# A change to a kernel

A Trainium2 kernel in raw Bass. Each change is traced through the code before it is run; then its result is given, and at the end why.

## The inputs

From the reference program:

~~~python
D_MODEL = 1024
BATCH = 1
SEQ = 512
DEPTH = 2
PLE_DIM = 256
A_HEADS = 8
A_HEAD_DIM = 64
IDX_HEADS = 4
IDX_DIM = 64
TOPK_MAX = 256
B_HEADS = 8
B_NOPE = 64
B_ROPE = 32
B_V = 64
Q_LORA = 384
KV_LORA = 256
C_CH = 512
CONV_W = 31
N_BRANCH = 3
BRANCH_W = 512
FF = (8 * D_MODEL + 3 * 256 - 1) // (3 * 256) * 256
ROPE_THETA = 10000.0
Q_BLOCK = 128
LN_EPS = 1e-5
RMS_EPS = 1e-6
ALPHA = (2 * DEPTH) ** 0.25
OUT_SCALE = (8 * DEPTH) ** -0.25
IN_SIZES = (A_HEADS * A_HEAD_DIM, A_HEAD_DIM, A_HEAD_DIM,
            IDX_HEADS * IDX_DIM, IDX_DIM, IDX_HEADS,
            Q_LORA, KV_LORA, B_ROPE,
            2 * C_CH,
            N_BRANCH * D_MODEL)
IN_SPLITS = tuple(int(v) for v in np.cumsum(IN_SIZES)[:-1])
N_IN = int(sum(IN_SIZES))
kernel_name = "hybrid_dsa_mla_conformer_deepnorm"
_drawn_inputs = setup_inputs
def setup_inputs(seed: int = 0) -> dict:
    key = jax.random.key(seed)
    ks = jax.random.split(key, 24)
    f32 = jnp.float32
    nrm = lambda k, shp, sc: jax.random.normal(k, shp, f32) * sc
    L, D = DEPTH, D_MODEL
    offset = jax.random.randint(ks[2], (BATCH, 1), 0, SEQ, dtype=jnp.int32)
    return {
        "x": nrm(ks[0], (BATCH, SEQ, D), 1.0),
        "p": nrm(ks[1], (DEPTH, BATCH, SEQ, PLE_DIM), 1.0),
        "positions": offset + jnp.arange(SEQ, dtype=jnp.int32)[None, :],
        "w_in": nrm(ks[3], (L, D, N_IN), D ** -0.5),
        "b_gate": nrm(ks[4], (L, N_BRANCH, D), 0.02),
        "q_norm_g": 1.0 + nrm(ks[5], (L, Q_LORA), 0.02),
        "w_uq": nrm(ks[6], (L, Q_LORA, B_HEADS * (B_NOPE + B_ROPE)), Q_LORA ** -0.5),
        "kv_norm_g": 1.0 + nrm(ks[7], (L, KV_LORA), 0.02),
        "w_ukv": nrm(ks[8], (L, KV_LORA, B_HEADS * (B_NOPE + B_V)), KV_LORA ** -0.5),
        "conv_w": nrm(ks[9], (L, CONV_W, C_CH), CONV_W ** -0.5),
        "conv_b": nrm(ks[10], (L, C_CH), 0.02),
        "conv_ln_g": 1.0 + nrm(ks[11], (L, C_CH), 0.02),
        "conv_ln_b": nrm(ks[12], (L, C_CH), 0.02),
        "w_branch": nrm(ks[13], (L, N_BRANCH, BRANCH_W, D), BRANCH_W ** -0.5 * OUT_SCALE),
        "w_out": nrm(ks[14], (L, D, D), D ** -0.5 * OUT_SCALE),
        "ln1_g": 1.0 + nrm(ks[15], (L, D), 0.02),
        "ln1_b": nrm(ks[16], (L, D), 0.02),
        "w_ffn_in": nrm(ks[17], (L, D, 2 * FF), D ** -0.5),
        "w_ffn_out": nrm(ks[18], (L, FF, D), FF ** -0.5 * OUT_SCALE),
        "w_ple_gate": nrm(ks[19], (L, D, D), D ** -0.5),
        "w_ple_proj": nrm(ks[20], (L, PLE_DIM, D), PLE_DIM ** -0.5 * OUT_SCALE),
        "ln2_g": 1.0 + nrm(ks[21], (L, D), 0.02),
        "ln2_b": nrm(ks[22], (L, D), 0.02),
    }
def setup_inputs(seed=0):
    import zlib
    import numpy as np
    out = dict(_drawn_inputs(seed))
    spreads = {}
    factors = {'b_gate': 8.0,
     'q_norm_g': 8.0,
     'w_uq': 3.286,
     'kv_norm_g': 8.0,
     'conv_b': 8.0,
     'conv_ln_g': 8.0,
     'conv_ln_b': 8.0}
    for name, (base, spread) in spreads.items():
        noise = np.random.default_rng([zlib.crc32(name.encode()), seed]).standard_normal(out[name].shape)
        drawn = base * np.exp(spread * noise) if base else spread * noise
        out[name] = __import__('jax').numpy.asarray(drawn.astype(out[name].dtype))
    for name, factor in factors.items():
        out[name] = (out[name] * factor).astype(out[name].dtype)
    return out
~~~

## The kernel

This version passes the check below. Parts that the changes do not touch are left out, as marked.

~~~python
from contextlib import ExitStack
import numpy as np
import concourse.bass as bass
from concourse import mybir
ALU = mybir.AluOpType
ACT = mybir.ActivationFunctionType
F32 = mybir.dt.float32
F32R = mybir.dt.float32r
I32 = mybir.dt.int32
P = 128
D = 1024
S = 512
L = 2
NT = S // P
DK = D // P
# ... lines 16 to 19 left out
BH, BN, BR, BV = 8, 64, 32, 64
# ... lines 21 to 24 left out
FF = (8 * D + 3 * 256 - 1) // (3 * 256) * 256
FK = FF // P
# ... lines 27 to 37 left out
C_CKV = C_CQ + QL
C_KR = C_CKV + KVL
# ... lines 40 to 45 left out
TOKEN_GROUPS = [("idx", 452, 2, 4), ("cq", 416, 2, 4), ("ckv", 256, 4, 2), ("qa", 512, 2, 4)]
TOKEN_GROUPS += [("uq", 384, 2, 2)] * 2 + [("ukv", 512, 2, 1)] * 2
GROUP_K = {"idx": DK, "cq": DK, "ckv": DK, "qa": DK, "uq": QL // P, "ukv": KVL // P}
# ... lines 49 to 52 left out
T_GATE = T_U + 6 + 4
# ... lines 54 to 57 left out
T_PG = T_PP + 4
T_FI = T_PG + DK
T_FO = T_FI + 2 * FK
PARTS = -(-FK // DK)
TILES = T_FO + PARTS * DK
assert TILES % 4 == 0
TILE = 1024
LEAD = 3
WS = 4
# ... lines 67 to 75 left out
START = 1
# ... lines 77 to 119 left out
    for slot in range(SLOTS):
# ... lines 121 to 125 left out
        if slot in PREP:
# ... lines 127 to 131 left out
        if slot in PREP and PREP[slot][0] == "B":
# ... lines 133 to 155 left out
    if mixer == "B":
        return 4 * n - 5 if n >= 2 else None
    return UNITS // 2 + 8 * (n - 2) + 7 if n >= 2 else 4 * (BH - 2 + n) + 3
# ... lines 159 to 165 stand in the diff
HT = TILE // 2
RING = 2 * WS
KH = DK // 2
FFN_UNITS = []
for _j in range(NS):
    FFN_UNITS += [("a11", _j), ("s3", _j)] + ([("s4", _j - 1)] if _j else [])
    FFN_UNITS += [("s2", _j), ("a12", _j), ("a22", _j), ("s1", _j)]
FFN_UNITS.append(("s4", NS - 1))
UNIT_AT = {u: i for i, u in enumerate(FFN_UNITS)}
NU = len(FFN_UNITS)
LOW_UNITS = [u for u in FFN_UNITS if u[0] not in ("a11", "a12", "a22")]
LOW_UNIT_AT = {u: i for i, u in enumerate(LOW_UNITS)}
# ... lines 178 to 187 stand in the diff
            dve.append((i - 4 + 0.5, ("low", i)))
    for j in range(NS):
        at = {kind: UNIT_AT[(kind, j)] for kind in PRODUCT}
        act += [(at["a11"] + 1, ("m1", j)), (at["s3"] + 1, ("m7", j)), (at["s2"] + 1, ("u2", j)),
                (at["a12"] + 2, ("th first", j)), (at["a22"] + 3, ("high first", j)), (at["s4"] + 1, ("th second", j)),
                (at["s4"] + 3, ("high second", j))]
        dve += [(at["a12"] + 1, ("c11", j)), (at["a22"] + 1, ("c21", j)), (at["s1"] + 1, ("c22", j)),
                (at["a22"] + 2, ("product first", j)), (at["a22"] + 4, ("low first", j)),
                (at["s4"] + 2, ("product second", j)), (at["s4"] + 4, ("low second", j)),
# ... lines 197 to 206 stand in the diff
    if t < T_FI + 2 * NS:
        return T_FI // 2 + (t - T_FI) // 4 + 1
    return T_FI // 2 + NS // 2 + (t - T_FI - 2 * NS) // 2 + 1
RAWS = raw_count(TILES - 1)
# ... lines 211 to 231 left out
        self.engine, self.semaphore, self.base, self.n = engine, semaphore, 0, 0
# ... lines 233 to 241 left out
def build(nc, x_t, ple_t, pos, freq, weights, params, out):
    with ExitStack() as ctx:
        BASE = 2176
        def sb(name, offset, shape, dt=F32):
            return nc.alloc_sbuf_tensor_at("sb_" + name, shape, dt, offset=BASE + offset)
        def sem(name):
            return ctx.enter_context(nc.semaphore(name))
        xh = sb("xh", 0, [P, DK, S], F32R)
        xl = sb("xl", 16384, [P, DK, S], F32R)
        wraw = sb("wraw", 32768, [P, 2, TILE])
        wh = sb("wh", 40960, [P, WS, TILE], F32R)
        wl = sb("wl", 57344, [P, WS, TILE], F32R)
# ... lines 254 to 261 left out
        A0 = 84480
# ... lines 263 to 309 left out
        hh = sb("hh", A0 + 0, [P, FK, S], F32R)
        hl = sb("hl", A0 + 45056, [P, FK, S], F32R)
        u = sb("u", A0 + 90112, [P, DK, S])
        pp = sb("pp", A0 + 61440, [P, DK, S])
        th = sb("th", 78336, [P, 2, S])
        th_half, up_half = [[th[:, i, HALF * c:HALF * c + HALF] for c in range(2)] for i in range(2)]
        t_raw = sb("t_raw", A0 + 8192, [P, 4, KH, HALF])
# ... lines 317 to 324 stand in the diff
        sq = [sb("sq0", A0 + 55296, [P, 2, S]), sb("sq1", A0 + 110592, [P, 2, S])]
        psums = small[:, 0:8]
        rinv = small[:, 30:32]
# ... lines 328 to 338 left out
        psum = ctx.enter_context(nc.psum_tensor("banks", [P, 8, 512], F32))
        raw_loaded = [sem("raw_loaded0"), sem("raw_loaded1")]
        hi_ready, lo_ready, tile_used = sem("hi_ready"), sem("lo_ready"), sem("tile_used")
# ... lines 342 to 380 left out
        p_high, p_low, pp_out, ple_th, h_done, ffn_th, ffn_s, ffn_high = (
            sem("p_high"), sem("p_low"), sem("pp_out"), sem("ple_th"), sem("h_done"), sem("ffn_th"), sem("ffn_s"),
            sem("ffn_high"))
        raw2_loaded = [sem("raw2_loaded0"), sem("raw2_loaded1")]
        x_raw = sem("x_raw")
# ... lines 386 to 392 stand in the diff
            sem("th_first"), sem("th_second"), sem("product_first"), sem("product_second"), sem("high_first"),
            sem("high_second"))
        vec = sem("vec")
# ... lines 396 to 401 left out
            return (ga, gb)[g][:, j] if g < 2 else gc[j // 4][:, j % 4]
        def conv(j):
            return hconv[:, j, CW - 1:CW - 1 + S]
# ... lines 405 to 419 stand in the diff
        @block.sync
        def _(sp):
            for t in range(2):
                sp.dma_start(wraw[:, t, :], weights[t]).then_inc(raw_loaded[t], 16)
# ... lines 424 to 426 left out
            def load(t, tile):
                sp.wait_ge(lo_ready, tile - 1)
                sp.dma_start(wraw[:, t, :], weights[bass.ds(tile, 1)].rearrange("a p n -> (a p) n")).then_inc(
                    raw_loaded[t], 16)
            def load_block(j, c, layer, tile):
                sp.wait_ge(lo_ready, tile - 3)
                loaded = (raw_loaded, raw2_loaded)[j % 2][c]
                sp.dma_start(raw_tile(j, c), weights[bass.ds(tile, 1)].rearrange("a p n -> (a p) n")).then_inc(loaded, 16)
            for layer in range(L):
                first = layer * TILES
                with sp.Fori(first // 2 + (layer == 0), (first + T_FI) // 2 + 1) as m:
# ... lines 438 to 442 left out
                with sp.Fori((first + T_FI) // 2 + NS + 1, (first + TILES) // 2) as m:
# ... lines 444 to 450 left out
        def _(pool):
# ... lines 452 to 458 left out
            nc.gpsimd.affine_select(out=ident[:], in_=ident[:], compare_op=ALU.not_equal, fill=1.0, base=0,
                                    pattern=[[-1, P]], channel_multiplier=1).then_inc(consts_ready, 1)
            nc.gpsimd.affine_select(out=causal[:, S - P:S], in_=causal[:, S - P:S], compare_op=ALU.is_ge, fill=NEG,
# ... lines 462 to 468 stand in the diff
                                    ALU.subtract).then_inc(lo_ready, 1)
            for k in range(1, WS):
                low(k, 0)
            def tiles(layer, a, b):
                with pool.Fori(layer * TILES // WS + a // WS, layer * TILES // WS + b // WS) as i:
                    for k in range(WS):
                        low(k, i * WS)
# ... lines 476 to 491 left out
            for layer in range(L):
# ... lines 493 to 531 left out
                tiles(layer, T_OUT, T_FI)
                for _, (what, n) in FFN_POOL:
                    kind, j = FFN_UNITS[n]
                    pool.wait_ge(unit_high, layer * NU + (n + 1))
                    if kind != "a11":
# ... lines 537 to 543 stand in the diff
                nc.gpsimd.tensor_tensor(u[:, j], u[:, j], sq[1][:, 0], ALU.subtract).then_inc(centered_out, 1)
            pool.wait_ge(scale_copied, 1)
            for k, j in enumerate(POOL_OUT):
# ... lines 547 to 552 left out
        for g, (name, ncol, nk, tiles) in enumerate(TOKEN_GROUPS):
            col[g] = sum(n for gg, (nm, n, _, _) in enumerate(TOKEN_GROUPS) if gg < g and nm == name)
            for k in range(tiles):
# ... lines 556 to 561 left out
        def _(act):
# ... lines 563 to 565 left out
            for s in (ssq_ready, warmed):
                act.sem_inc(s, START)
            act.wait_ge(consts_ready, 4)
# ... lines 569 to 577 stand in the diff
            def attention(layer, first):
                units, turns = layer * UNITS, layer * TURNS
                def arrived(kind, n, part=""):
                    act.wait_ge(turned, turns + (TURN_AT[(kind, n, part)] + 1))
                def rope_keys():
                    arrived("rope", 0)
                    bank = BANK_AT[("rope", 0, "")]
                    nc.scalar.activation(k_h[BN:BQ, 0, :], psum[BN:BQ, bank, :], ACT.Copy).then_inc(rope_high, 1)
                    nc.scalar.activation(k_h[BN:BQ, 1, :], psum[BN:BQ, bank, :], ACT.Copy).then_inc(turn_out, 1)
                def prepare(which):
# ... lines 588 to 593 left out
                    if mixer == "A":
                        nc.scalar.activation(q_h[0:AD, n % 2, :], psum[0:AD, bank, :], ACT.Copy)
                        nc.scalar.activation(q_l[AD:P, n % 2, :], psum[AD:P, bank, :], ACT.Copy).then_inc(turn_out, 1)
                    else:
                        nc.scalar.activation(q_h[0:BQ, n % 2, :], psum[0:BQ, bank, :], ACT.Copy).then_inc(turn_out, 1)
                def prepare_keys(which):
# ... lines 600 to 602 left out
                    nc.scalar.activation(k_h[0:BN, n % 2, :], psum[0:BN, bank, :], ACT.Copy).then_inc(turn_out, 1)
                    nc.scalar.activation(ukv_r[:, :, n * P:n * P + BN], ukv[:, :, n * P + BN:n * P + P],
                                         ACT.Copy).then_inc(v_high, 1)
# ... lines 606 to 611 left out
                def probabilities(n):
                    p = pbuf[:, n % 3, 0:width(n % NT)]
                    act.wait_ge(rinv_ready, units + (n + 1))
                    nc.scalar.activation(p, p, ACT.Copy, scale=rinv[:, n % 2:n % 2 + 1]).then_inc(prob_ready, 1)
                def turned_probabilities(n):
# ... lines 617 to 622 left out
                    nc.scalar.activation(dst, src, ACT.Copy).then_inc(turn_out, 1)
                def value_part(m):
# ... lines 625 to 628 left out
                    nc.scalar.activation(low_part[own, m % 2, :], psum[other, BANK_AT[("value", m, "")], 0:256],
                                         ACT.Copy).then_inc(part_out, 1)
                for kind, n in STEPS:
# ... lines 632 to 652 left out
                    if kind == "slot" and n == KA_SLOT:
                        nc.scalar.activation(ka_h[:], ka_t[:], ACT.Copy).then_inc(ka_high, 1)
                        nc.scalar.activation(idx_r[:, :, G_VA - AD:G_VA], h_idx[:, :, G_VA:G_VA + AD],
                                             ACT.Copy).then_inc(va_high, 1)
                    if kind == "slot" and n in Y_SPLIT:
# ... lines 658 to 661 left out
                        nc.scalar.activation(yh[1][:, c], yb[:, c], ACT.Copy).then_inc(y_high, 1)
# ... lines 663 to 672 left out
            def deviation(layer, n):
                act.wait_ge(warmed, layer * 2 + (n + 1 + START))
# ... lines 675 to 696 left out
            for layer in range(L):
                first = layer * TILES
                for kind, n in FRONT:
                    if kind == "first half":
                        continue
                    if kind == "tile":
# ... lines 703 to 714 left out
                        if n in tile_group:
                            g, k = tile_group[n]
                            name, ncol, _, tiles = TOKEN_GROUPS[g]
# ... lines 718 to 734 left out
                        if n in (7, 9):
                            src, c, nn = (h_cq, QL, 0) if n == 7 else (h_ckv, KVL, NT)
                            for b in range(NT):
                                act.wait_ge(group_out, layer * OUTS + (8 if n == 7 else 12))
                                act.wait_ge(ssq_ready, layer * 8 + (nn + b + START))
# ... lines 740 to 744 left out
                    else:
                        bank = n % 4
                        act.wait_ge(scratch_ready, layer * SCRATCH + (n + 1))
                        if n < 4:
                            dst = (qi_t[:, 0], qi_t[:, 1], ki_t[:], ka_t[:])[n]
                            nc.scalar.activation(dst, psum[:, bank, :], ACT.Copy).then_inc(scratch_act, 1)
# ... lines 751 to 763 left out
                for c in range(4):
                    nc.scalar.activation(yh[0][:, c], ya[:, c], ACT.Copy).then_inc(y_high, 1)
# ... lines 766 to 768 left out
                def swish(j):
# ... lines 770 to 774 left out
                    if j >= 1:
                        act.wait_ge(y2_ready, layer * CK + j)
                        nc.scalar.activation(yh[2][:, j - 1], conv(j - 1), ACT.Copy, scale=0.5).then_inc(y_high, 1)
                for q in range(12):
# ... lines 779 to 786 left out
                    if q >= 8:
                        for c in range(2):
                            n = 2 * (q - 8) + c
                            act.wait_ge(merged, layer * DK + (n + 1))
                            nc.scalar.activation(mh[:, n], gb[:, n], ACT.Copy, scale=0.5).then_inc(merged_high, 1)
                act.wait_ge(ple_loaded, layer * 16 + 16)
                act.wait_ge(tile_used, first + (T_OUT + START))
                nc.scalar.activation(ph[:], praw[:], ACT.Copy).then_inc(p_high, 1)
# ... lines 795 to 811 left out
                def embedding_out(q):
                    act.wait_ge(tile_used, first + (T_PP + q + 1 + START))
# ... lines 814 to 816 left out
                for j in range(DK):
                    norm_high(layer, 0, j)
                    if j % 2 == 0:
                        embedding_out(j // 2)
                        if j < 6:
                            high(T_PP + j // 2 + 1 + LEAD, first)
                def ffn(what, n):
                    at = layer * NS
                    used = layer * NU + 1
                    if what == "high":
                        kind, j = FFN_UNITS[n]
                        if n < RING:
                            act.wait_ge(tile_used, first + (T_FI - WS + n // 2 + 1 + START))
                        else:
                            act.wait_ge(unit_used, used + (n - RING))
                        if kind in ("a11", "a12", "a22"):
                            c = 0 if kind == "a12" else 1
                            if j % 2:
# ... lines 835 to 847 stand in the diff
                    elif what == "m1":
                        act.wait_ge(unit_used, used + UNIT_AT[("a11", n)])
                        if at + n > 0:
                            act.wait_ge(c11_ready, at + n)
                        nc.scalar.activation(m1[:], psum[:, A_BANK[n % 2], 0:HALF], ACT.Copy).then_inc(m1_copied, 1)
                    elif what == "m7":
                        act.wait_ge(unit_used, used + UNIT_AT[("s3", n)])
                        if at + n > 0:
                            act.wait_ge(c22_ready, at + n)
                        nc.scalar.activation(m7[:], psum[:, E_BANK, 0:HALF], ACT.Copy).then_inc(m7_copied, 1)
                    elif what == "u2":
                        act.wait_ge(unit_used, used + UNIT_AT[("s2", n)])
                        if at + n > 0:
                            act.wait_ge(c21_ready, at + n)
                        nc.scalar.activation(u2[:], psum[:, A_BANK[n % 2], 0:HALF], ACT.Copy).then_inc(u2_copied, 1)
                    elif what == "th first":
                        act.wait_ge(c11_ready, at + (n + 1))
                        nc.scalar.activation(th_half[0], psum[:, G_BANK, 0:HALF], ACT.Tanh,
                                             scale=0.5).then_inc(th_first, 1)
                    elif what == "high first":
                        act.wait_ge(product_first, at + (n + 1))
                        nc.scalar.activation(hh[:, n, 0:HALF], psum[:, G_BANK, 0:HALF], ACT.Copy,
                                             scale=-0.5).then_inc(high_first, 1)
                    elif what == "th second":
                        act.wait_ge(unit_used, used + UNIT_AT[("s4", n)])
                        nc.scalar.activation(th_half[1], psum[:, A_BANK[n % 2], 0:HALF], ACT.Tanh,
                                             scale=0.5).then_inc(th_second, 1)
                    elif what == "high second":
                        act.wait_ge(product_second, at + (n + 1))
                        nc.scalar.activation(hh[:, n, HALF:S], psum[:, A_BANK[n % 2], 0:HALF], ACT.Copy,
# ... lines 878 to 884 stand in the diff
                    if k == 0:
                        for j in range(DK):
                            act.wait_ge(x_ready, layer * 16 + (DK + j + 1))
                            nc.scalar.activation(u[:, j], u[:, j], ACT.Identity, bias=column("l1b", j)).then_inc(x_raw, 1)
                    if k == DK - 2:
                        for n in range(WS):
                            ffn("high", n)
                    gate(T_PG + k, first, PG_BANK[k], psum[:, PG_BANK[k], :], 0.0, ple_th)
                    if 1 <= k < 5:
                        act.wait_ge(t_made, layer * 4 + k)
                        nc.scalar.activation(t_hi[:, k - 1], t_raw[:, k - 1], ACT.Copy,
                                             scale=1.0 if k < 3 else -1.0).then_inc(t_high, 1)
                for _, (what, n) in FFN_ACT:
                    if what != "high" or n >= WS:
# ... lines 899 to 905 stand in the diff
                    act.wait_ge(ffn_s, layer * NR + (q - NS + 1))
                    nc.scalar.activation(hh[:, q, :], th[:, c, :], ACT.Copy, scale=0.5).then_inc(ffn_high, 1)
                for k in range(PARTS * DK):
                    if T_FO + k + LEAD < TILES or layer < L - 1:
                        high(T_FO + k + LEAD, first)
# ... lines 911 to 914 left out
                if layer < L - 1:
                    high(LEAD, first + TILES)
                    for j in range(DK):
                        norm_high(layer, 1, j)
                else:
                    act.wait_ge(mean_spread, layer * 2 + 2)
                    nc.scalar.activation(sq[1][:, 0], psum[:, STAT[1], :], ACT.Copy).then_inc(mean_copied, 1)
                    act.wait_ge(z_ready, layer * 16 + (DK + 1))
                    nc.scalar.activation(sq[1][:, 1], psum[:, STAT[1] + 1, :], ACT.Copy).then_inc(scale_copied, 1)
# ... lines 924 to 933 left out
        def _(pe):
# ... lines 935 to 938 left out
            def arrived(t, first):
                pe.wait_ge(lo_ready, first + (t + 1))
            def project(t, first, src_h, src_l, nk, outs, ready=None, ks=None):
# ... lines 942 to 949 stand in the diff
                            ready(k)
                        last = three(psum[:, bank, :], h[:, k, c * P:c * P + P], lw[:, k, c * P:c * P + P],
                                     src_h[:, k], src_l[:, k], k == 0, k == nk - 1)
                if ks[-1] == nk - 1:
                    last.then_inc(tile_used, 1)
            def group(t, layer, first):
                g, part = tile_group[t]
                name, ncol, nk, tiles = TOKEN_GROUPS[g]
# ... lines 958 to 971 left out
                lw = wl[:, t % WS, :].rearrange("p (k n) -> p k n", k=nk)[:, :, 0:ncol]
                for kk in range(min(nk, GROUP_K[name] - nk * part)):
# ... lines 974 to 978 left out
                    for b in range(NT):
# ... lines 980 to 983 left out
                        last = nc.tensor.matmul(o, tl_, h[:, kk], start=False, stop=(k == GROUP_K[name] - 1))
                last.then_inc(tile_used, 1)
            def scratch(n, layer):
# ... lines 987 to 997 left out
                if n < SCRATCH_T:
                    for b in range(NT):
# ... lines 1000 to 1007 left out
                        last = nc.tensor.transpose(psum[:, n % 4, b * P:b * P + P], src, ident[:])
                else:
                    qt, h = logit(n)
                    rows = slice(ID * (h % 2), ID * (h % 2) + ID)
                    last = nc.tensor.matmul(psum[:, n % 4, 0:width(qt)], qi_t[rows, h // 2, qt * P:qt * P + P],
                                            ki_t[rows, 0:width(qt)], start=True, stop=True)
                last.then_inc(scratch_ready, 1)
            def attention(layer, first):
# ... lines 1016 to 1027 left out
                def turn_blocks(kind, n, part, blocks, rows):
                    bank = bank_for(kind, n, part)
                    for b, src in enumerate(blocks):
                        last = nc.tensor.transpose(psum[0:rows, bank, b * P:b * P + P], src, ident[:])
                    last.then_inc(turned, 1)
# ... lines 1033 to 1040 left out
                def score(n):
# ... lines 1042 to 1054 left out
                    else:
                        if n == UNITS // 2:
                            pe.wait_ge(ka_ready, layer + 1)
                        both = (q_h, q_l)[hd % 2][:, (hd - BH) // 2 % 2, at]
                        nc.tensor.matmul(bank, both, ka_h[:, 0:w], start=True, stop=False)
                        nc.tensor.matmul(bank, both, ka_l[:, 0:w], start=False, stop=True).then_inc(score_ready, 1)
                def value(m):
# ... lines 1062 to 1074 left out
                    for i, (b, pt) in enumerate(passes):
                        q0 = P if b == diagonal else 0
                        v = ukv_r[:, b, hd * P:hd * P + P] if hd < BH else idx_r[:, b, G_VA - AD:G_VA + AD]
                        last = nc.tensor.matmul(psum[:, bank, q0:256], v, pt[half][:, b, q0:256], start=(i == 0),
# ... lines 1079 to 1081 left out
                for kind, n in STEPS:
                    if kind == "part":
# ... lines 1084 to 1089 left out
                        last = three(psum[:, 6 + t % 2, :], wh[:, (T_GATE + t) % WS, c], wl[:, (T_GATE + t) % WS, c],
# ... lines 1091 to 1109 left out
            def down(t, part, first, bank, start, stop):
                arrived(t, first)
                blocks = min(DK, FK - part * DK)
                for b in range(blocks):
                    k, c = part * DK + b, slice(b * P, b * P + P)
                    last = three(psum[:, bank, :], wh[:, t % WS, c], wl[:, t % WS, c], hh[:, k], hl[:, k],
# ... lines 1116 to 1123 left out
            def norm(layer, n, before=None, between=None):
                mean, scale, by_mean, by_square = [psum[:, b, :] for b in (STAT[n], STAT[n] + 1, STAT[n] + 1, 2)]
                def by_token(bank, block):
                    for b in range(NT):
                        last = nc.tensor.matmul(bank[:, b:b + 1], block[:, b * P:b * P + P], ones_d[:, 0:1], start=True,
# ... lines 1129 to 1145 left out
            def embedding(q, c, layer, first):
# ... lines 1147 to 1153 left out
                lw = wl[:, q % WS, 0:4 * P].rearrange("p (k n) -> p k n", k=2)
                for k in range(2):
                    last = three(psum[:, 4 + 2 * (q % 2) + c, :], h[:, k, c * P:c * P + P], lw[:, k, c * P:c * P + P],
# ... lines 1157 to 1165 left out
            for layer in range(L):
# ... lines 1167 to 1207 left out
                def side_by_side(t, bank, src_h, src_l, ready):
                    for c in range(2):
                        arrived(t + c, first)
                    for kk in range(DK):
                        ready(kk)
                        cols = slice(kk * P, kk * P + P)
                        for c in range(2):
                            last = three(psum[:, bank + c, :], wh[:, (t + c) % WS, cols], wl[:, (t + c) % WS, cols],
                                         src_h[:, kk], src_l[:, kk], kk == 0, kk == DK - 1)
                            if kk == DK - 1:
                                last.then_inc(tile_used, 1)
# ... lines 1219 to 1234 left out
                for k in range(0, DK, 2):
                    if k == 2:
                        pe.wait_ge(pp_out, layer * DK + DK)
                    if k == 6:
                        pe.wait_ge(h_done, layer * (DK + FK) + (2 + 2))
                    side_by_side(T_PG + k, PG_BANK[k], xh, xl, x_block if k == 0 else lambda kk: None)
                def unit(i):
                    kind, j = FFN_UNITS[i]
                    at = layer * NS + j
                    if kind in ("a12", "a22"):
                        arrived(T_FI + 2 * j + (kind == "a22"), first)
                    elif kind == "a11":
                        pe.wait_ge(a11_low, at + 1)
                    else:
                        pe.wait_ge(unit_low, layer * NLOW + (LOW_UNIT_AT[(kind, j)] + 1))
                    if kind == "a11" and j >= 2:
                        pe.wait_ge(h_done, layer * (DK + FK) + (DK + j - 1 + 2))
                    elif kind == "s3":
                        if j == 0:
                            pe.wait_ge(h_done, layer * (DK + FK) + (3 + 2))
# ... lines 1255 to 1257 left out
                    elif kind == "s4":
                        pe.wait_ge(c22_ready, at + 1)
                    elif kind == "s2":
                        pe.wait_ge(m1_copied, at + 1)
                    elif kind == "a12":
                        if j == 0:
                            pe.wait_ge(h_done, layer * (DK + FK) + (4 + 2))
                        else:
                            pe.wait_ge(c11_ready, at)
                    elif kind == "a22":
                        pe.wait_ge(m7_copied, at + 1)
                    elif kind == "s1":
                        pe.wait_ge(u2_copied, at + 1)
                    bank = {"a12": B_BANK, "s3": E_BANK, "a22": E_BANK}.get(kind, A_BANK[j % 2])
                    source, k0, token = PRODUCT[kind]
                    onto = kind not in ("a11", "a12", "s3")
                    for k in range(KH):
# ... lines 1275 to 1279 left out
                        last = three(psum[:, bank, 0:HALF], ring(wh, i)[:, c], ring(wl, i)[:, c], tok_h, tok_l,
                                     k == 0 and not onto, k == KH - 1, onto)
                    last.then_inc(unit_used, 1)
                for i in range(NU - 1):
                    unit(i)
                pe.sem_inc(tile_used, 2 * NS)
# ... lines 1286 to 1296 stand in the diff
                    for part in range(PARTS):
                        pe.wait_ge(h_done, layer * (DK + FK) + (DK + min(DK * (part + 1), FK) + 2))
                        down(T_FO + PARTS * j + part, part, first, 2 + j % 2, part == 0, part == PARTS - 1)
# ... lines 1300 to 1303 left out
        def _(dve):
            v = nc.vector
            steps = Steps(dve, vec)
            def rope(x, heads, half, c0, dst, done, count):
                x1, x2 = x[:, :, :, 0:half], x[:, :, :, half:2 * half]
                c = cos[:, :, c0:c0 + half].unsqueeze(2).to_broadcast([P, NT, heads, half])
                s = sin[:, :, c0:c0 + half].unsqueeze(2).to_broadcast([P, NT, heads, half])
# ... lines 1311 to 1322 left out
            dve.sem_inc(h_done, 2)
# ... lines 1324 to 1490 left out
            def norm(layer, n, start, tile):
                x0, g, b = layer * 16 + 8 * n, ("l1g", "l2g")[n], ("l1b", "l2b")[n]
                last = n == 1 and layer == L - 1
# ... lines 1494 to 1584 left out
            for layer in range(L):
# ... lines 1586 to 1673 left out
                def branch(q):
                    pair, br = q % 4, (1, 0, 2)[q // 4]
                    dve.wait_ge(tile_used, first + (T_BR + q + 1 + START))
# ... lines 1677 to 1745 left out
                def ffn(what, n):
                    at = layer * NS
                    used = layer * NU + 1
                    if what == "low":
                        kind, j = FFN_UNITS[n]
# ... lines 1751 to 1770 stand in the diff
                        v.tensor_tensor(raw_unit("s2", n), raw_unit("s1", n), raw_unit("a11", n),
                                        ALU.add).then_inc(sum2, 1)
                    elif what == "sum4":
                        dve.wait_ge(sum2, at + (n + 1))
                        if n >= 1:
                            dve.wait_ge(unit_low, layer * NLOW + (LOW_UNIT_AT[("s4", n - 1)] + 1))
                        v.tensor_tensor(raw_unit("s4", n), raw_unit("s2", n), raw_unit("a12", n),
                                        ALU.add).then_inc(sum4, 1)
                    elif what == "c11":
                        dve.wait_ge(unit_used, used + UNIT_AT[("a12", n)])
                        dve.wait_ge(m1_copied, at + (n + 1))
                        steps.wait()
                        v.tensor_tensor(psum[:, G_BANK, 0:HALF], psum[:, B_BANK, 0:HALF], m1[:],
                                        ALU.add).then_inc(c11_ready, 1)
                    elif what == "c21":
                        dve.wait_ge(unit_used, used + UNIT_AT[("a22", n)])
# ... lines 1787 to 1789 left out
                        v.tensor_tensor(up_half[0], psum[:, E_BANK, 0:HALF], u2[:], ALU.add).then_inc(c21_ready, 1)
                    elif what == "c22":
                        dve.wait_ge(unit_used, used + UNIT_AT[("s1", n)])
# ... lines 1793 to 1809 left out
                    elif what == "low second":
                        dve.wait_ge(high_second, at + (n + 1))
                        v.scalar_tensor_tensor(hl[:, n, HALF:S], psum[:, A_BANK[n % 2], 0:HALF], -0.5,
                                               hh[:, n, HALF:S].bitcast(F32), ALU.mult, ALU.subtract).then_inc(h_done, 1)
                dve.wait_ge(pp_out, layer * DK + DK)
                dve.wait_ge(t_made, made + 4)
                for j in range(DK):
# ... lines 1817 to 1824 left out
                    v.scalar_tensor_tensor(u[:, j], u[:, j], ALPHA, bank, ALU.mult, ALU.add).then_inc(h_done, 1)
# ... lines 1826 to 1839 left out
                for q in range(NS, FK):
# ... lines 1841 to 1845 left out
                    dve.wait_ge(tile_used, first + (T_FI + 2 * q + 2 + START))
                    v.tensor_tensor(tc, tc, psum[:, TAIL_BANKS[q - NS][1], :], ALU.mult).then_inc(ffn_s, 1)
                    dve.wait_ge(ffn_high, layer * NR + (q - NS + 1))
                    v.scalar_tensor_tensor(hl[:, q, :], tc, 0.5, hh[:, q, :].bitcast(F32), ALU.mult,
                                           ALU.subtract).then_inc(h_done, 1)
# ... lines 1851 to 1864 left out
def weight_tiles(w_in, w_uq, w_ukv, w_branch, w_out, w_ffn_in, w_ffn_out, w_ple_gate, w_ple_proj):
# ... lines 1866 to 1869 left out
    tiles = [token_tiles(idx, 452, 2), token_tiles(cq, 416, 2), token_tiles(cols(C_CKV, C_KR), 256, 4),
# ... lines 1871 to 1888 left out
        (a11, a12), (a21, a22) = [np.split(fi[b:b + 1], 2, axis=2) for b in (j, FK + j)]
# ... lines 1890 to 1897 left out
    return np.concatenate(tiles, axis=0)
_OUT = (P, DK, S)
def kernel(x, p, positions, w_in, b_gate, q_norm_g, w_uq, kv_norm_g, w_ukv, conv_w, conv_b, conv_ln_g, conv_ln_b,
# ... lines 1901 to 1909 left out
    tiles = np.concatenate([weight_tiles(*[w[i] for w in ws]) for i in range(L)], axis=0)
# ... lines 1911 to 1928 left out
    args = [nc.dram_tensor(n, a.shape, mybir.dt.from_np(a.dtype), kind="ExternalInput").ap()
            for n, a in arrays.items()]
    args.append(nc.dram_tensor("out", _OUT, F32, kind="ExternalOutput").ap())
# ... lines 1932 to 1935 left out
~~~

## The check

Each version is built for the chip and then run in the instruction-level simulator with its race detector on. The run must end, and the outputs must be finite and agree with the reference within bounds. A version can fail by a data race, a semaphore race, a deadlock, NaN or inf, wrong values, a read of memory that it has not written, or a refusal by the build. The simulator fills memory that was never written with NaN and refuses most reads of bytes that still belong to an earlier tile.

## Change 1, to the kernel above

~~~diff
--- before.py
+++ after.py
@@ -159,7 +159,7 @@
 def ready_at(unit):
     half = UNITS // 2
     return ("prep", ("B", unit // NT), "k") if unit < half else ("prep", ("A", (unit - half) // (2 * NT)), "")
-NS = 18
+NS = 20
 NR = FK - NS
 PG_BANK = [2 + k // 2 * 2 % 6 + k % 2 for k in range(DK)]
 HALF = S // 2
@@ -178,10 +178,10 @@
 NLOW = len(LOW_UNITS)
 PRODUCT = {"a11": ("x", 0, 0), "a12": ("x", KH, 0), "s4": ("x", KH, HALF), "s1": ("t", 0, 0), "s3": ("t", 1, 0),
            "s2": ("t", 2, 0), "a22": ("t", 3, 0)}
-A_BANK, E_BANK, B_BANK, G_BANK, S2_BANK, S4_BANK = (0, 1), 4, 5, 2, 6, 7
-TAIL_BANKS = ((3, 6), (7, 5), (4, 6), (7, 5))
+A_BANK, E_BANK, B_BANK, G_BANK, S1_BANK, S2_BANK, S4_BANK = (0, 1), 4, 5, 2, 3, 6, 7
+TAIL_BANKS = ((3, 6), (7, 5))
 def ffn_steps():
-    act, dve, pool = [], [(-6, ("sum31", 0))], []
+    act, dve, pool = [], [(-6, ("sum3", 0)), (-4.6, ("sum1", 0))], []
     for i, (kind, j) in enumerate(FFN_UNITS):
         act.append((i - (6 if kind in ("a12", "a22") else 5) + 0.5, ("high", i)))
         if kind not in ("a11", "a12", "a22"):
@@ -197,10 +197,13 @@
                 (at["s2"] - 6, ("sum2", j)), (at["a11"] - 1 + 0.6, ("sum4", j))]
         pool += [(at[kind] - 5, ("low", at[kind])) for kind in ("a11", "a12", "a22")]
         if j < NS - 1:
-            dve.append((UNIT_AT[("a11", j + 1)] - 6 if j else -0.2, ("sum31", j + 1)))
-    act += [(NU - 4 + 0.6, ("tile", 2 * NS)), (NU - 2 + 0.6, ("tile", 2 * NS + 1)), (NU + 0.6, ("tile", 2 * NS + 2))]
+            at = UNIT_AT[("a11", j + 1)]
+            dve += [(at - 6 if j else -0.2, ("sum3", j + 1)), (at - 4.4, ("sum1", j + 1))]
+    act += [(NU - 6 + 0.6, ("tile", 2 * NS)), (NU - 4 + 0.6, ("tile", 2 * NS + 1)), (NU - 2 + 0.6, ("tile", 2 * NS + 2))]
     return [sorted(steps, key=lambda step: step[0]) for steps in (act, dve, pool)]
 FFN_ACT, FFN_DVE, FFN_POOL = ffn_steps()
+def slot(t):
+    return (t + 2) % WS if T_FI + 2 * NS <= t < T_FO else t % WS
 def raw_count(t):
     if t < T_FI + 4:
         return t // 2 + 1
@@ -317,8 +320,8 @@
         t_hi = sb("t_hi", A0 + 106496, [P, 4, KH, HALF], F32R)
         t_lo = sb("t_lo", A0 + 122880, [P, 4, KH, HALF], F32R)
         m1, m7, u2 = [sb(n, A0 + 139264 + 1024 * i, [P, HALF]) for i, n in enumerate(("m1", "m7", "u2"))]
-        wraw2 = sb("wraw2", A0 + 36864, [P, 2, TILE])
-        wsum = sb("wsum", A0 + 81920, [P, 2, 2, HT])
+        wraw2 = [sb("wraw2a", A0 + 40960, [P, TILE]), sb("wraw2b", A0 + 86016, [P, TILE])]
+        wl_raw = sb("wl_raw", 57344, [P, WS, TILE])
         ph = sb("ph", A0 + 0, [P, 2, S], F32R)
         pl = sb("pl", A0 + 4096, [P, 2, S], F32R)
         sums = [sb("sums0", A0 + 34816, [P, 2, S]), sb("sums1", A0 + 106496, [P, 2, S])]
@@ -386,7 +389,7 @@
         t_made, t_high, t_low = sem("t_made"), sem("t_high"), sem("t_low")
         unit_high, unit_low, unit_used = sem("unit_high"), sem("unit_low"), sem("unit_used")
         a11_low = sem("a11_low")
-        sum31, sum2, sum4 = sem("sum31"), sem("sum2"), sem("sum4")
+        sum1, sum3, sum2, sum4 = sem("sum1"), sem("sum3"), sem("sum2"), sem("sum4")
         m1_copied, m7_copied, u2_copied = sem("m1_copied"), sem("m7_copied"), sem("u2_copied")
         c11_ready, c21_ready, c22_ready = sem("c11_ready"), sem("c21_ready"), sem("c22_ready")
         th_first, th_second, product_first, product_second, high_first, high_second = (
@@ -405,15 +408,15 @@
         def column(name, j):
             return par[:, PAR[name] + j:PAR[name] + j + 1]
         def raw_tile(j, c):
-            return (wraw, wraw2)[j % 2][:, c, :]
+            return wraw2[c][:] if j % 2 else wraw[:, c, :]
         def raw_unit(kind, j):
             if kind in ("a12", "a21"):
                 return raw_tile(j, 0)[:, 0:HT] if kind == "a21" else raw_tile(j, 0)[:, HT:TILE]
             if kind in ("a11", "a22"):
                 return raw_tile(j, 1)[:, 0:HT] if kind == "a11" else raw_tile(j, 1)[:, HT:TILE]
-            if kind in ("s1", "s3"):
-                return wsum[:, j % 2, 0 if kind == "s3" else 1, :]
-            return psum[:, S2_BANK if kind == "s2" else S4_BANK, :]
+            if kind == "s3":
+                return ring(wl_raw, UNIT_AT[("s3", j)])
+            return psum[:, {"s1": S1_BANK, "s2": S2_BANK, "s4": S4_BANK}[kind], :]
         def ring(w, i):
             return w[:, i % RING // 2, i % 2 * HT:i % 2 * HT + HT]
         block = ctx.enter_context(nc.Block())
@@ -462,7 +465,7 @@
                                     base=0, pattern=[[-1, P]], channel_multiplier=1).then_inc(consts_ready, 1)
             def low(t, first):
                 pool.wait_ge(hi_ready, first + (t + 1))
-                nc.gpsimd.tensor_tensor(wl[:, t % WS, :], wraw[:, t % 2, :], wh[:, t % WS, :].bitcast(F32),
+                nc.gpsimd.tensor_tensor(wl[:, slot(t), :], wraw[:, t % 2, :], wh[:, slot(t), :].bitcast(F32),
                                         ALU.subtract).then_inc(lo_ready, 1)
             pool.wait_ge(hi_ready, 1)
             nc.gpsimd.tensor_tensor(wl[:, 0, FIRST:TILE], wraw[:, 0, FIRST:TILE], wh[:, 0, FIRST:TILE].bitcast(F32),
@@ -537,7 +540,9 @@
                         pool.wait_ge(sum4, layer * NS + (j + 1))
                     nc.gpsimd.tensor_tensor(ring(wl, n), raw_unit(kind, j), ring(wh, n).bitcast(F32),
                                             ALU.subtract).then_inc(a11_low if kind == "a11" else lo_ready, 1)
-                tiles(layer, T_FI + 2 * NS, TILES)
+                for t in range(T_FI + 2 * NS, T_FO):
+                    low(t, first)
+                tiles(layer, T_FO, TILES)
             pool.wait_ge(u_ready, L * 16 + 2)
             pool.wait_ge(mean_copied, 1)
             for j in POOL_OUT:
@@ -569,9 +574,10 @@
             act.wait_ge(warmed, START)
             nc.scalar.activation(warm, eps_ln, ACT.Copy).then_inc(warmed, 1)
             def high(t, first):
-                act.wait_ge(tile_used, first + (max(t - (WS - 1), 0) + START))
+                last = t - 2 if T_FO <= t < T_FO + 2 else t - WS
+                act.wait_ge(tile_used, first + (max(last + 1, 0) + START))
                 act.wait_ge(raw_loaded[t % 2], 16 * (first // TILES * RAWS + raw_count(t)))
-                nc.scalar.activation(wh[:, t % WS, :], wraw[:, t % 2, :], ACT.Copy).then_inc(hi_ready, 1)
+                nc.scalar.activation(wh[:, slot(t), :], wraw[:, t % 2, :], ACT.Copy).then_inc(hi_ready, 1)
             def gate(t, first, bank, dst, bias, done):
                 act.wait_ge(tile_used, first + (t + 1 + START))
                 nc.scalar.activation(dst, psum[:, bank, :], ACT.Tanh, scale=0.5, bias=bias).then_inc(done, 1)
@@ -835,13 +841,11 @@
                                 act.wait_ge(raw2_loaded[c], 16 * (layer * NS // 2 + (j + 1) // 2))
                             else:
                                 act.wait_ge(raw_loaded[c], 16 * (layer * RAWS + raw_count(T_FI + 2 * j + c)))
-                        elif kind in ("s1", "s3"):
-                            act.wait_ge(sum31, at + (j + 1))
                         else:
-                            act.wait_ge(sum2 if kind == "s2" else sum4, at + (j + 1))
+                            act.wait_ge({"s1": sum1, "s2": sum2, "s3": sum3, "s4": sum4}[kind], at + (j + 1))
                         nc.scalar.activation(ring(wh, n), raw_unit(kind, j), ACT.Copy).then_inc(unit_high, 1)
                     elif what == "tile":
-                        act.wait_ge(unit_used, used + (NU - RING + {0: 3, 1: 5, 2: 7}[n - 2 * NS]))
+                        act.wait_ge(unit_used, used + (NU - RING + 2 * (n - 2 * NS) + 1))
                         if n == 2 * NS:
                             act.sem_inc(hi_ready, 2 * NS)
                         high_tile(T_FI + n)
@@ -878,7 +882,7 @@
                                              scale=-0.5).then_inc(high_second, 1)
                 def high_tile(t):
                     act.wait_ge(raw_loaded[t % 2], 16 * (layer * RAWS + raw_count(t)))
-                    nc.scalar.activation(wh[:, t % WS, :], wraw[:, t % 2, :], ACT.Copy).then_inc(hi_ready, 1)
+                    nc.scalar.activation(wh[:, slot(t), :], wraw[:, t % 2, :], ACT.Copy).then_inc(hi_ready, 1)
                 for k in range(DK):
                     if k + LEAD < DK:
                         high(T_PG + k + LEAD, first)
@@ -899,7 +903,10 @@
                         ffn(what, n)
                 for q in range(NS, FK):
                     c = q % 2
-                    high(T_FI + 2 * q + LEAD, first)
+                    if q == NS:
+                        ffn("tile", 2 * NS + LEAD)
+                    else:
+                        high(T_FI + 2 * q + LEAD, first)
                     act.wait_ge(h_done, layer * (DK + FK) + (DK + q + 1))
                     gate(T_FI + 2 * q, first, TAIL_BANKS[q - NS][0], th[:, c, :], 0.0, ffn_th)
                     high(T_FI + 2 * q + 1 + LEAD, first)
@@ -942,8 +949,8 @@
                 ks = range(nk) if ks is None else ks
                 arrived(t, first)
                 n = len(outs) * P
-                h = wh[:, t % WS, 0:nk * n].rearrange("p (k n) -> p k n", k=nk)
-                lw = wl[:, t % WS, 0:nk * n].rearrange("p (k n) -> p k n", k=nk)
+                h = wh[:, slot(t), 0:nk * n].rearrange("p (k n) -> p k n", k=nk)
+                lw = wl[:, slot(t), 0:nk * n].rearrange("p (k n) -> p k n", k=nk)
                 for c, bank in enumerate(outs):
                     for k in ks:
                         if ready is not None and c == 0:
@@ -1286,11 +1293,11 @@
                 for q in range(NS, FK):
                     if q >= NS + 2:
                         pe.wait_ge(ffn_s, layer * NR + (q - NS - 1))
+                    if q == NS + 1:
+                        pe.wait_ge(h_done, layer * (DK + FK) + (DK + NS + 2))
                     project(T_FI + 2 * q, first, xh, xl, DK, [TAIL_BANKS[q - NS][0]])
                     if q == NS:
                         unit(NU - 1)
-                    if q == NS + 1:
-                        pe.wait_ge(h_done, layer * (DK + FK) + (DK + NS + 2))
                     project(T_FI + 2 * q + 1, first, xh, xl, DK, [TAIL_BANKS[q - NS][1]])
                 for j in range(DK):
                     pe.wait_ge(u_ready, layer * 16 + (DK + j + 1))
@@ -1751,20 +1758,26 @@
                         dve.wait_ge(unit_high, layer * NU + (n + 1))
                         v.tensor_tensor(ring(wl, n), raw_unit(kind, j), ring(wh, n).bitcast(F32),
                                         ALU.subtract).then_inc(unit_low, 1)
-                    elif what == "sum31":
-                        j = n
+                    elif what == "sum3":
+                        i, j = UNIT_AT[("s3", n)], n
                         for c in range(2):
                             if j % 2:
                                 dve.wait_ge(raw2_loaded[c], 16 * (layer * NS // 2 + (j + 1) // 2))
                             else:
                                 dve.wait_ge(raw_loaded[c], 16 * (layer * RAWS + raw_count(T_FI + 2 * j + c)))
-                        if j >= 2:
-                            dve.wait_ge(unit_low, layer * NLOW + (LOW_UNIT_AT[("s1", j - 2)] + 1))
-                        a21 = raw_unit("a21", j).unsqueeze(1).to_broadcast([P, 2, HT])
-                        both = raw_tile(j, 1).rearrange("p (c n) -> p c n", c=2)
-                        v.tensor_tensor(wsum[:, j % 2], both, a21, ALU.add).then_inc(sum31, 1)
+                        if i < RING:
+                            dve.wait_ge(tile_used, first + (T_FI - WS + i // 2 + 1 + START))
+                        else:
+                            dve.wait_ge(unit_used, used + (i - RING))
+                        v.tensor_tensor(raw_unit("s3", j), raw_unit("a11", j), raw_unit("a21", j),
+                                        ALU.add).then_inc(sum3, 1)
+                    elif what == "sum1":
+                        if n >= 1:
+                            dve.wait_ge(unit_low, layer * NLOW + (LOW_UNIT_AT[("s1", n - 1)] + 1))
+                        v.tensor_tensor(raw_unit("s1", n), raw_unit("a22", n), raw_unit("a21", n),
+                                        ALU.add).then_inc(sum1, 1)
                     elif what == "sum2":
-                        dve.wait_ge(sum31, at + (n + 1))
+                        dve.wait_ge(sum1, at + (n + 1))
                         if n >= 1:
                             dve.wait_ge(unit_low, layer * NLOW + (LOW_UNIT_AT[("s2", n - 1)] + 1))
                             dve.wait_ge(sum4, at + n)
~~~

### Trace

1. The hunks, in order.
 - NS goes from 18 to 20, so NR = FK - NS.
 - S1_BANK = 3 is new; TAIL_BANKS shrinks to two pairs; step sum31 splits into sum3 and sum1, with sum1(0) at -4.6.
 - Sum times per j and the times of the three "tile" steps change; `slot(t)` is new.
 - wraw2 becomes two buffers at A0+40960 and A0+86016; wsum goes; wl_raw aliases wl at 57344.
 - Semaphores sum1 and sum3 replace sum31.
 - raw_unit: s3 lives in the wl ring, s1 in PSUM bank 3.
 - Pool `low`, Act `high`, `high_tile` and PE `project` use slot(t); four tail lows are unrolled.
 - The `high` wait, the tile waits and the tail loop's first high change.
 - The PE h_done wait moves ahead of a project.
 - The DVE sum code is rewritten.

2. Sizes. FF = 8959 // 768 * 256 = 2816, FK = 22, NS = 20, NR = 2, two tail pairs for q = 20, 21. NU = 6 + 7*19 + 1 = 140. T_FI is a multiple of 4, since TILES is and TILES - T_FI = 44 + 24. Tail tiles are T_FI+40 to T_FI+43.

3. Do the tail slots match the ring? Units 132,133 sit at ring 4,5 (slot 2); 134,135 in slot 3; 136,137 in slot 0; 138,139 in slot 1. slot(T_FI+40..43) = 2,3,0,1. The wait `used + (NU - RING + 2 * (n - 2 * NS) + 1)` gives units 133, 135, 137, 139 for the four tiles. Each covers the pair whose slot is taken. For T_FO and T_FO+1 (slots 0,1) the earlier users are tiles T_FO-2 and T_FO-1, and `last = t - 2` names them; T_FO+2 has last = T_FO-2, later than the needed T_FO-4. Closed.

4. Could Act stall PE at those tiles? The last high, unit 139 (s4), sorts at 134.5, before tile 40 at 134.6, and unit 133 does not depend on a tile. The fourth tile waits on unit 139, issued by PE in the q == NS pass after project(T_FI+40), which needs only tile 40. The second project of that pass needs tile 41. Both are supplied earlier. The moved h_done wait for q = 21 asks DK + NS + 2, the s4(19) lows included; those need only unit 139 and Act's "second" steps in FFN_ACT, ahead of the tail. Closed.

5. Space of the raw buffers. hh blocks 0..19 end at A0+40960, and wraw2a takes 40960..45056, the last two hh blocks. hl blocks 0..19 end at A0+86016, and wraw2b takes up to 90112, where u begins. pp ends at A0+77824 and t_raw at A0+24576. Tail q = 20 writes those blocks only after the ring units have been used. No overlap on the printed lines.

6. s3 through the ring. sum3(j) writes wl ring position i % 8 after `unit_used` for i - RING, or for i = 1 after tile_used for T_FI - 4. High waits sum3, low subtracts in place on the same elements. The old wl tenant was read by PE before that wait passed. Operands are SBUF fp32 for the DVE. Closed.

7. Raw reloading. load_block for c = 0 waits lo_ready up to a12(j-2) low; Pool reaches that after sum4(j-2), which waits sum2, which waits sum1. The a11 low is earlier on Pool. sum3's operands were read before s3's high, which precedes a12's high. Closed.

8. s1 in bank 3. DVE writes fp32 into PSUM, and sum2 has s1 as its only PSUM input; legal. Steady state: sum1(n) waits for the s1(n-1) low, and that low follows its high. sum2(n-1) also reads bank 3, and s1(n-1)'s high comes long after it. For middle trips nothing else uses bank 3: A 0,1, G 2, E 4, B 5, S2 6, S4 7. The tail uses bank 3 only at project(T_FI+40); is s1(19) still being read? Tile 40 waits unit 133, while s1(19) is unit 7*19+5 = 138, and PE issues the project only after unit 138, whose unit_low wait covers the DVE read and high. Closed.

9. The first trip of sum1. Who else holds bank 3 then? `PG_BANK = [2 + k // 2 * 2 % 6 + k % 2 ...]` gives 2,3,4,5,6,7,2,3, so gate tiles k = 1 and k = 7 use bank 3. Act runs, at `if k == DK - 2`, `ffn("high", n)` for n = 0..3, before `gate(T_PG + 6)` and `gate(T_PG + 7)`. n = 2 is ("s2", 0), whose high waits `sum2` 1. sum2(0) now begins with `dve.wait_ge(sum1, at + (n + 1))`. So sum1(0) must have written bank 3 before Act can reach gate 6 or gate 7.

10. Does something place that write outside the life of k = 7 in bank 3? PE starts `side_by_side(T_PG + 6, ...)` into banks 2 and 3 after `h_done` 2+2, that is after DVE finished j = 0, 1. sum1(0) itself waits nothing for n = 0; by DVE order it follows sum3(0), which waits the raw tiles and tile_used for T_PG+4. No wait names T_PG+7. PE at k = 6 has no wait on sum1. So the DVE write into bank 3 and the matmuls of T_PG+7 run with no edge between them. The DVE placement (lines 1817 to 1839) is left out, but the Act chain fixes it before j = 6 at the latest. Were it before j = 1, it would land after PE finished T_PG+4, with bank 3 still holding k = 1's gate; that is a clobber too.

11. Even with lucky timing, gate 7 writes tanh to `psum[:, 3, :]` after sum1(0), and the s1 high (unit 5, not among n < WS) reads bank 3 later. So s1(0) is lost and gate 7's input may be lost. The old code kept this pair in wsum in SBUF, while S2_BANK 6 and S4_BANK 7 belong to gates 4 and 5, which Act has already handled by then. The Trainium skill's PSUM page makes TensorE and VectorE in one bank × quadrant together a collision, so the conflict is a true one.

12. Weighing. Slot rotation, tail waits and buffer moves hold. The fault is sum1(0) in bank 3 against the k = 7 gate tile: unordered DVE write and PE accumulation, with Act's in-place tanh on top. Wrong values would follow on any schedule, but the race detector should meet the unordered bank access first.

Verdict before the run: it fails with a data race (chance of passing: 4 in 100).

### Result

The version failed with a data race.

~~~text
PsumBankConflict: PSUM bank conflict (core 0): DVE WRITE(banks) and the earlier PE WRITE(banks) both use PSUM bank 3, partitions 0-31, and nothing orders them: the earlier instruction is PE instruction #2642 and engine DVE is only synchronized with PE instructions through #2618.
Prior Instruction I-8706 :  PE Matmult out=[dt.float32@banks_set+1536:[[4096, 128], [1, 512]]] in=[dt.float32r@sb_xh_49_set+1536:[[4096, 128], [1, 512]], dt.float32r@sb_wl_53_set+3456:[[4096, 128], [1, 128]]] start_tensor_calc=False stop_tensor_calc=False tile_size=(128, 128) tile_position=(0, 0) 
Current Instruction I-18979 : DVE TensorTensor out=[dt.float32@banks_set+1536:[[4096, 128], [1, 512]]] in=[dt.float32@sb_wraw_51_set+1536:[[2048, 128], [1, 512]], dt.float32@sb_wraw_51_set:[[2048, 128], [1, 512]]] op=AluOpType.add  update:S[sum1]++1
~~~

## Trying a fix

Steps 9 and 10 found it: "DVE WRITE(banks)" is sum1(0), and PE #2642 is a T_PG + 7 matmul in bank 3, beyond #2618. sum2(0) forces that early write. Since s2 = s3 + a22, sum1(0) can wait; Pool must then hold the raw reload.

~~~diff
--- before.py
+++ after.py
@@ -182,5 +182,5 @@
 TAIL_BANKS = ((3, 6), (7, 5))
 def ffn_steps():
-    act, dve, pool = [], [(-6, ("sum3", 0)), (-4.6, ("sum1", 0))], []
+    act, dve, pool = [], [(-6, ("sum3", 0)), (1.4, ("sum1", 0))], []
     for i, (kind, j) in enumerate(FFN_UNITS):
         act.append((i - (6 if kind in ("a12", "a22") else 5) + 0.5, ("high", i)))
@@ -539,4 +539,5 @@
                     if kind != "a11":
                         pool.wait_ge(sum4, layer * NS + (j + 1))
+                        pool.wait_ge(sum1, layer * NS + (j + 1))
                     nc.gpsimd.tensor_tensor(ring(wl, n), raw_unit(kind, j), ring(wh, n).bitcast(F32),
                                             ALU.subtract).then_inc(a11_low if kind == "a11" else lo_ready, 1)
@@ -1757,4 +1758,6 @@
                         kind, j = FFN_UNITS[n]
                         dve.wait_ge(unit_high, layer * NU + (n + 1))
+                        if kind == "s3":
+                            dve.wait_ge(sum2, at + (j + 1))
                         v.tensor_tensor(ring(wl, n), raw_unit(kind, j), ring(wh, n).bitcast(F32),
                                         ALU.subtract).then_inc(unit_low, 1)
@@ -1775,12 +1778,14 @@
                         if n >= 1:
                             dve.wait_ge(unit_low, layer * NLOW + (LOW_UNIT_AT[("s1", n - 1)] + 1))
+                        else:
+                            dve.wait_ge(h_done, layer * (DK + FK) + (DK + 2))
                         v.tensor_tensor(raw_unit("s1", n), raw_unit("a22", n), raw_unit("a21", n),
                                         ALU.add).then_inc(sum1, 1)
                     elif what == "sum2":
-                        dve.wait_ge(sum1, at + (n + 1))
+                        dve.wait_ge(sum3, at + (n + 1))
                         if n >= 1:
                             dve.wait_ge(unit_low, layer * NLOW + (LOW_UNIT_AT[("s2", n - 1)] + 1))
                             dve.wait_ge(sum4, at + n)
-                        v.tensor_tensor(raw_unit("s2", n), raw_unit("s1", n), raw_unit("a11", n),
+                        v.tensor_tensor(raw_unit("s2", n), raw_unit("s3", n), raw_unit("a22", n),
                                         ALU.add).then_inc(sum2, 1)
                     elif what == "sum4":
~~~

Early highs no longer need s1(0), and h_done at DK + 2 puts sum1(0) after gate 7's last reader. Every sum2 precedes the low that overwrites s3, and Pool's sum1 wait protects a21 and a22 from reloading. The risk is the left-out DVE loop: a step at 1.4 taken before j = 7 would deadlock. The first six DVE steps keep the passing order, so that is unlikely; hidden buffer overlaps remain possible. Chance of passing: 77 in 100.

The patched version passed the check.

The run confirms the patch in the simulator, layers and reloads included; it was not run on a chip. It cures the fault: `sum1` for j = 0 now follows gate 7's DVE use. That a step at 1.4 comes after j = 7 was a guess at the left-out DVE loop, borne out by the pass. Given up is that sum's early start: unit 5's high, which waited for `sum1` already, can run only after the later sum. Pool's `sum1` wait is needed at j = 0, and DVE order already supplies it later. The `sum2` wait before the s3 low was not tested alone.

## Why change 1 failed

The deciding rule is the Trainium skill's on its PSUM page: two engines may not use one bank and quadrant unordered. Before the change `wsum` kept s1 in SBUF, so its early sum touched no bank.

A chip would be harmed: the page describes collision errors with lost data where the two accesses coincide, and at any timing gate 7's in-place tanh overwrites s1 before Act reads it for its high.

The trace in hindsight. The forecast before the first run was right. Steps 9 and 10 decided it, and both hold: Act's need for `sum2` comes before gates 6 and 7, and no edge joins `sum1` to tile `T_PG + 7`.

Step 10's placement of the write relative to j = 1 and j = 6 rested partly on left-out DVE lines. Step 11's lost s1 follows from Act's printed order but was not run. The pass of the patched version, which keeps the slot rotation, buffer placement and tail waits of steps 3 to 7, agrees with closing them.

Step 7 closed the reload through `sum2` waiting for `sum1`. The patched version drops that link, and Pool's own `sum1` wait takes its place. Step 6 names only unit 1 as waiting on `tile_used`. The s3 of j = 1 is unit 7, also below `RING`, so its `sum3` waits for tile `T_FI - 1` and not for a unit; the closing of that step stands.

To carry over. When a change moves a scratch operand from SBUF into a PSUM bank, list the bank's users in the phase before the loop as well, and find what orders the first trip's write after the last of them: a wait, a chain of waits or, on one engine, an explicit drain.
